# A change to a kernel

A Trainium2 kernel in Tile. Each change is traced through the code before it is run; then its result is given, and at the end why.

## The inputs

From the reference program:

~~~python
D_MODEL = 2048
BATCH = 1
SEQ = 256
DEPTH = 2
N_A_LAYERS = DEPTH // 2
N_B_LAYERS = DEPTH - N_A_LAYERS
SSM_GROUP = 16
SSM_GROUPS = D_MODEL // SSM_GROUP
SSM_STATE = 64
SCAN_CHUNK = 128
HEAD_DIM = 128
N_HEADS = D_MODEL // HEAD_DIM
DILATION_CFG = ((128, 1), (512, 4), (2048, 16))
N_GROUPS = len(DILATION_CFG)
ATTN_BLOCK = 128
D_FF = -(-8 * D_MODEL // (3 * 256)) * 256
EPS = 1e-6
kernel_name = 'yoco_s5_dilated_window_hybrid'
_drawn_inputs = setup_inputs
def setup_inputs(seed: int = 0) -> dict:
    key = jax.random.key(seed)
    ks = jax.random.split(key, 24)
    f32 = jnp.float32
    d = D_MODEL
    qkv_w = N_HEADS * HEAD_DIM
    nrm = lambda k, shape, scale: jax.random.normal(k, shape, f32) * scale
    n_idx = jnp.arange(SSM_STATE, dtype=f32)
    x = jax.random.normal(ks[0], (BATCH, SEQ, d), f32)
    mix_norm = 1.0 + nrm(ks[1], (DEPTH, d), 0.02)
    ffn_norm = 1.0 + nrm(ks[2], (DEPTH, d), 0.02)
    ssm_a_re = -0.5 + nrm(ks[3], (N_A_LAYERS, SSM_GROUPS, SSM_STATE), 0.01)
    ssm_a_im = math.pi * n_idx + nrm(ks[4], (N_A_LAYERS, SSM_GROUPS, SSM_STATE), 0.01)
    ssm_log_dt = jax.random.uniform(ks[5], (N_A_LAYERS, SSM_GROUPS), f32, math.log(1e-3), math.log(1e-1))
    ssm_b_re = nrm(ks[6], (N_A_LAYERS, SSM_GROUPS, SSM_STATE, SSM_GROUP), SSM_GROUP ** -0.5)
    ssm_b_im = nrm(ks[7], (N_A_LAYERS, SSM_GROUPS, SSM_STATE, SSM_GROUP), SSM_GROUP ** -0.5)
    ssm_c_re = nrm(ks[8], (N_A_LAYERS, SSM_GROUPS, SSM_GROUP, SSM_STATE), SSM_STATE ** -0.5)
    ssm_c_im = nrm(ks[9], (N_A_LAYERS, SSM_GROUPS, SSM_GROUP, SSM_STATE), SSM_STATE ** -0.5)
    ssm_d = nrm(ks[10], (N_A_LAYERS, d), 1.0)
    w_glu = nrm(ks[11], (N_A_LAYERS, d, 2 * d), d ** -0.5)
    kv_norm = 1.0 + nrm(ks[12], (d,), 0.02)
    w_kv = nrm(ks[13], (d, 2 * qkv_w), d ** -0.5)
    k_norm = 1.0 + nrm(ks[14], (HEAD_DIM,), 0.02)
    w_q = nrm(ks[15], (N_B_LAYERS, d, N_GROUPS * qkv_w), d ** -0.5)
    q_norm = 1.0 + nrm(ks[16], (N_B_LAYERS, N_GROUPS, HEAD_DIM), 0.02)
    w_o = nrm(ks[17], (N_B_LAYERS, qkv_w, d), qkv_w ** -0.5)
    w_gate_up = nrm(ks[18], (DEPTH, d, 2 * D_FF), d ** -0.5)
    w_down = nrm(ks[19], (DEPTH, D_FF, d), D_FF ** -0.5)
    return {'x': x, 'mix_norm': mix_norm, 'ffn_norm': ffn_norm,
            'ssm_a_re': ssm_a_re, 'ssm_a_im': ssm_a_im, 'ssm_log_dt': ssm_log_dt,
            'ssm_b_re': ssm_b_re, 'ssm_b_im': ssm_b_im, 'ssm_c_re': ssm_c_re, 'ssm_c_im': ssm_c_im,
            'ssm_d': ssm_d, 'w_glu': w_glu, 'kv_norm': kv_norm, 'w_kv': w_kv, 'k_norm': k_norm,
            'w_q': w_q, 'q_norm': q_norm, 'w_o': w_o, 'w_gate_up': w_gate_up, 'w_down': w_down}
def setup_inputs(seed=0):
    import zlib
    import numpy as np
    out = dict(_drawn_inputs(seed))
    spreads = {}
    factors = {'mix_norm': 5.224,
     'ffn_norm': 2.847,
     'ssm_a_re': 8.0,
     'kv_norm': 6.842,
     'k_norm': 8.0,
     'q_norm': 8.0}
    for name, (base, spread) in spreads.items():
        noise = np.random.default_rng([zlib.crc32(name.encode()), seed]).standard_normal(out[name].shape)
        drawn = base * np.exp(spread * noise) if base else spread * noise
        out[name] = jnp.asarray(drawn.astype(out[name].dtype))
    for name, factor in factors.items():
        out[name] = (out[name] * factor).astype(out[name].dtype)
    return out
~~~

## The kernel

This version passes the check below. Parts that the changes do not touch are left out, as marked.

~~~python
import itertools
import math
from contextlib import ExitStack
import numpy as np
import concourse.bacc as bacc
import concourse.bass as bass
import concourse.tile as tile
from concourse import bass_utils, mybir
from concourse._compat import with_exitstack
FP32 = mybir.dt.float32
F32R = mybir.dt.float32r
I32 = mybir.dt.int32
AF = mybir.ActivationFunctionType
ALU = mybir.AluOpType
AX = mybir.AxisListType
PSUM = bass.MemoryType.PSUM
P = 128
D = 2048
SEQ = 256
KT = 16
DFF = 5632
NF = DFF // 512
NH = 16
HD = 128
NG = 3
GI = 16
NS = 64
EPS = 1e-6
SM_SCALE = float(HD) ** -0.5
BIG = 1e30
MAGIC = 12582912.0
# ... lines 32 to 35 left out
TWO_PI_2 = 0.0019350051879882812
TWO_PI_3 = 2.0 * math.pi - TWO_PI_1 - TWO_PI_2
SIN_C = [-1.66666666e-01, 8.33333133e-03, -1.98408945e-04, 2.75266386e-06, -2.39095852e-08]
COS_C = [-4.99999995e-01, 4.16666407e-02, -1.38884035e-03, 2.47618853e-05, -2.60770891e-07]
EXP_C = [1.0 / math.factorial(k) for k in range(8)]
NW = 14
LEAD = 16
class InOrder:
    def __init__(self, tc, engine):
        self.tc, self.engine = tc, engine
    def __getattr__(self, name):
        call = getattr(self.engine, name)
        return lambda *a, **k: self.tc.keep_in_program_order(call(*a, **k))
class Net:
    def __init__(self, ctx, tc, io):
        self.ctx, self.tc, self.nc, self.io = ctx, tc, tc.nc, io
        nc = self.nc
        self.const = ctx.enter_context(tc.tile_pool(name="const", bufs=1))
        self.xres = ctx.enter_context(tc.tile_pool(name="xres", bufs=2))
        self.act = ctx.enter_context(tc.tile_pool(name="act", bufs=6))
        self.ps_mm = ctx.enter_context(tc.tile_pool(name="ps_mm", bufs=4, space=PSUM))
        self.ps_tr = ctx.enter_context(tc.tile_pool(name="ps_tr", bufs=2, space=PSUM))
        self.ps_ms = ctx.enter_context(tc.tile_pool(name="ps_ms", bufs=2, space=PSUM))
        self.ident = self.const.tile([P, P], FP32, name="ident")
        self.mhalf = self.const.tile([P, 8], FP32, name="mhalf")
        nc.gpsimd.memset(self.mhalf, -0.5)
        self.now, self.todo = 0, {}
    def alloc_x(self):
        t = [self.xres.tile([P, 4, 512], FP32, name="xr", tag="xr") for _ in range(2)]
        self.x = [[t[th][:, nb] for nb in range(4)] for th in range(2)]
    def act_tile(self):
        return self.act.tile([P, 8, 2, SEQ], F32R, name="actt", tag="actt")
    def act_raw(self, shape):
        return self.act.tile(shape, FP32, name="actr", tag="actt")
    def open_weights(self):
        tc = self.tc
        self.wraw = self.ctx.enter_context(tc.tile_pool(name="wraw", bufs=3, side="right", reuse_waits="tile"))
        self.wsp = self.ctx.enter_context(tc.tile_pool(name="wsp", bufs=3, side="right", reuse_waits="tile"))
    def load_chunk(self, src):
        raw = self.wraw.tile([P, 4, 512], FP32, name="raw")
        self.nc.sync.dma_start(out=raw, in_=src)
        return raw
    def split(self, raw, half, scalar=None, vector=None):
        r = raw[:, 2 * half:2 * half + 2]
        hi = self.wsp.tile([P, 2, 512], F32R, name="whi")
        lo = self.wsp.tile([P, 2, 512], F32R, name="wlo")
        (scalar or self.nc.scalar).copy(out=hi, in_=r)
        (vector or self.nc.vector).tensor_tensor(out=lo, in0=r, in1=hi.bitcast(FP32), op=ALU.subtract)
        return [(hi[:, k], lo[:, k]) for k in range(2)]
    def warm(self, n, src, tensor):
        ps = self.ps_tr.tile([P, P], FP32, name="tr")
        for _ in range(n):
            tensor.matmul(ps, lhsT=src, rhs=src, start=True, stop=True)
    def open_block(self, n):
        return [[self.ps_mm.tile([P, 512], FP32, name="mm") for _ in range(2)], 0, n]
    def products(self, blk, ws, lhs, tensor=None):
        ps, k, n = blk
        matmul = (tensor or self.nc.tensor).matmul
        for hi, lo in ws:
            a = lhs[k]
            for th in range(2):
                ts = slice(th * P, (th + 1) * P)
                matmul(ps[th], lhsT=a[:, 0, ts], rhs=hi, start=(k == 0), stop=False)
                matmul(ps[th], lhsT=a[:, 0, ts], rhs=lo, start=False, stop=False)
                matmul(ps[th], lhsT=a[:, 1, ts], rhs=hi, start=False, stop=(k == n - 1))
            k += 1
        blk[1] = k
    def feed(self, blk, src, lhs):
        raw = self.load_chunk(src)
        for ws in [self.split(raw, half) for half in range(2)]:
            self.products(blk, ws, lhs)
            for f in self.todo.pop(self.now, ()):
                f()
            self.now += 1
    def defer(self, n, f):
        self.todo.setdefault(self.now + n, []).append(f)
    def flush(self):
        for t in sorted(self.todo):
            for f in self.todo.pop(t):
                f()
    def block(self, srcs, lhs):
        blk = self.open_block(4 * len(srcs))
        for src in srcs:
            self.feed(blk, src, lhs)
        return blk[0]
    def residual(self, nb, ps, dst=None):
        nc = self.nc
        for th in range(2):
            nc.vector.tensor_tensor(out=(self.x[th][nb] if dst is None else dst[th]),
                                    in0=self.x[th][nb], in1=ps[th], op=ALU.add)
    def stats_begin(self):
        self.ss = [self.const.tile([P, 4], FP32, name=f"ss{th}", tag=f"ss{th}", bufs=2) for th in range(2)]
    def stats(self, work, nb):
        nc = self.nc
        for th in range(2):
            junk = work.tile([P, 512], FP32, name="junk")
            nc.scalar.activation(out=junk, in_=self.x[th][nb], func=AF.Square,
                                 accum_out=self.ss[th][:, nb:nb + 1])
    def stats_end(self):
        nc = self.nc
        rs = []
        for th in range(2):
            m = self.const.tile([P, 1], FP32, name=f"m{th}", tag=f"m{th}", bufs=2)
            r = self.const.tile([P, 1], FP32, name=f"r{th}", tag=f"r{th}", bufs=2)
            nc.vector.tensor_reduce(out=m, in_=self.ss[th], axis=AX.X, op=ALU.add)
            nc.vector.tensor_scalar(out=m, in0=m, scalar1=1.0 / D, scalar2=EPS, op0=ALU.mult, op1=ALU.add)
            nc.gpsimd.tensor_tensor(out=r, in0=m, in1=self.mhalf[:, 0:1], op=ALU.pow)
            rs.append(r)
        return rs
    def xT_part(self, nb, sets):
        nc = self.nc
        for kp in range(2):
            ps = self.ps_tr.tile([P, 2, SEQ], FP32, name="tr")
            for k in range(2):
                for th in range(2):
                    c = (2 * kp + k) * P
                    nc.tensor.transpose(out=ps[:, k, th * P:(th + 1) * P], in_=self.x[th][nb][:, c:c + P],
                                        identity=self.ident)
            for k in range(2):
                kt = 4 * nb + 2 * kp + k
                for gains, lhs in sets:
                    a, g = lhs[kt], gains[:, kt:kt + 1]
                    nc.scalar.activation(out=a[:, 0], in_=ps[:, k], func=AF.Copy, scale=g)
                    nc.vector.scalar_tensor_tensor(out=a[:, 1], in0=ps[:, k], scalar=g,
                                                   in1=a[:, 0].bitcast(FP32), op0=ALU.mult, op1=ALU.subtract)
    def new_lhs(self):
        t = [self.act_tile() for _ in range(2)]
        return [t[k // 8][:, k % 8] for k in range(KT)]
    def gain_tile(self, name):
        t = self.const.tile([P, KT], FP32, name=name)
        self.nc.sync.dma_start(out=t, in_=self.io[name])
        return t
    def s5_glu(self):
        tc, nc, io = self.tc, self.nc, self.io
        late = tc.alloc_tile_pool(name="s5late", bufs=1)
        early = tc.alloc_tile_pool(name="s5early", bufs=1, side="right")
        V = nc.vector
        T, A, G, W = (InOrder(tc, e) for e in (nc.tensor, nc.scalar, nc.gpsimd, nc.vector))
        xc = self.act_raw([P, 32, 2, 4, GI])
        spp = early.tile([P, 3, 64], FP32, name="spp")
        nc.sync.dma_start(out=spp, in_=io["sp"])
        ds = late.tile([P, 2, 64], FP32, name="ds")
        dmask = late.tile([P, GI], FP32, name="dmask")
        nc.sync.dma_start(out=ds, in_=io["dsk"])
        nc.sync.dma_start(out=dmask, in_=io["dmask"])
        pairs = early.tile([P, P], FP32, name="pairs")
# ... lines 182 to 184 left out
        bt = early.tile([P, 2, 64, GI], FP32, name="bt")
        gb = early.tile([P, 64, GI], FP32, name="gb")
# ... lines 187 to 189 left out
        masks = late.tile([P, 2], FP32, name="masks")
        nc.sync.dma_start(out=masks, in_=io["masks"])
        nc.sync.dma_start(out=self.ident, in_=io["ident"])
        ct = self.xres.tile([P, 2, 64, GI], FP32, name="ct", tag="xr")
        nc.sync.dma_start(out=ct, in_=io["c"])
        def tl(nm, n=64, dt=FP32):
            return early.tile([P, n], dt, name=nm)
        def ts(out, i, s1, s2, o0, o1=None):
            if o1 is None:
                V.tensor_scalar(out=out, in0=i, scalar1=s1, scalar2=None, op0=o0)
            else:
                V.tensor_scalar(out=out, in0=i, scalar1=s1, scalar2=s2, op0=o0, op1=o1)
        def stt(out, i, s, j, o0, o1):
            V.scalar_tensor_tensor(out=out, in0=i, scalar=s, in1=j, op0=o0, op1=o1)
        def tt(out, i, j, o, eng=None):
            (eng or V).tensor_tensor(out=out, in0=i, in1=j, op=o)
        def exp(out, x, nm):
            t, n, e = tl(nm + "t"), tl(nm + "n"), tl(nm + "e", 64, I32)
            ts(x, x, -87.0, 88.0, ALU.max, ALU.min)
            ts(t, x, LOG2E, MAGIC, ALU.mult, ALU.add)
            ts(n, t, -MAGIC, None, ALU.add)
            stt(x, n, -LN2_HI, x, ALU.mult, ALU.add)
            stt(x, n, -LN2_LO, x, ALU.mult, ALU.add)
            ts(e, n, float(2 ** 23), float(127 * 2 ** 23), ALU.mult, ALU.add)
            ts(t, x, EXP_C[7], None, ALU.mult)
            for k in range(6, 0, -1):
                stt(t, t, EXP_C[k], x, ALU.add, ALU.mult)
            stt(out, t, 1.0, e.bitcast(FP32), ALU.add, ALU.mult)
        ub = [self.act_raw([P, 16, 2, 2, NS])]
        mt = self.act_raw([P, 4, 64, GI])
        sts = [self.act_raw([P, NS, 2, 32]) for _ in range(2)]
        ub.append(self.act_raw([P, 16, 2, 2, NS]))
        G.memset(mt[:, 0:3], 0.0)
        for st in sts:
            G.memset(st[:, 0], 0.0)
        dsm = late.tile([P, 64, GI], FP32, name="dsm")
        def d_skip():
            tt(ds[:, 0], ds[:, 0], ds[:, 1], ALU.mult, G)
            tt(dsm, ds[:, 0].unsqueeze(2).broadcast_to([P, 64, GI]),
               dmask.unsqueeze(1).broadcast_to([P, 64, GI]), ALU.mult, G)
        ssc = early.tile([P, 2, 4], FP32, name="ssc")
        for q in range(2):
            for s in range(4):
                junk = early.tile([P, 32, GI], FP32, name="xjunk", tag="gt", bufs=3)
                A.activation(out=junk, in_=xc[:, 16 * q:16 * q + 16, :, s].rearrange("p j x i -> p (j x) i"),
                             func=AF.Square, accum_out=ssc[:, q, s:s + 1])
        ps = self.ps_ms.tile([P, 4], FP32, name="ms")
        for q in range(2):
            T.matmul(ps, lhsT=pairs, rhs=ssc[:, q], start=(q == 0), stop=(q == 1))
        rc = early.tile([P, 4], FP32, name="rc")
# ... lines 240 to 245 left out
        ang, q, sn, cs = tl("ang"), tl("q"), tl("sn"), tl("cs")
        tt(ang, li, dt, ALU.mult)
        ts(q, ang, 1.0 / (2.0 * math.pi), MAGIC, ALU.mult, ALU.add)
        ts(q, q, -MAGIC, None, ALU.add)
# ... lines 250 to 252 left out
        ts(ang, ang, 0.5, None, ALU.mult)
        tt(q, ang, ang, ALU.mult)
        for dst, cc in ((sn, SIN_C), (cs, COS_C)):
            ts(dst, q, cc[4], None, ALU.mult)
# ... lines 257 to 260 left out
        xr = tl("xr")
        ts(lr, spp[:, 0], -1e-4, None, ALU.min)
        tt(xr, lr, dt, ALU.mult)
        exp(mag, xr, "e2")
        lam = early.tile([P, 2, 64], FP32, name="lam")
        t1, t2 = tl("t1"), tl("t2")
        stt(t1, sn, 2.0, cs, ALU.mult, ALU.mult)
        tt(lam[:, 1], t1, mag, ALU.mult)
        stt(t2, sn, -2.0, sn, ALU.mult, ALU.mult)
        stt(lam[:, 0], t2, 1.0, mag, ALU.add, ALU.mult)
        def form(nm, z):
            f = late.tile([P, 2, 2, 64], FP32, name=nm)
            W.tensor_copy(out=f[:, 0, 0], in_=z[:, 0])
            W.tensor_copy(out=f[:, 1, 1], in_=z[:, 0])
            W.tensor_copy(out=f[:, 1, 0], in_=z[:, 1])
            W.tensor_scalar(out=f[:, 0, 1], in0=z[:, 1], scalar1=-1.0, scalar2=None, op0=ALU.mult)
            return f
        def cmul(out, f, z):
            pr = early.tile([P, 2, 2, 64], FP32, name="pr")
            tt(pr, f, z.unsqueeze(1).broadcast_to([P, 2, 2, 64]), ALU.mult, W)
            tt(out, pr[:, :, 0], pr[:, :, 1], ALU.add, W)
        pf = [form("pf1", lam)]
        W.tensor_scalar(out=rc, in0=ps, scalar1=1.0 / D, scalar2=EPS, op0=ALU.mult, op1=ALU.add)
        G.tensor_tensor(out=rc, in0=rc, in1=self.mhalf[:, 0:4], op=ALU.pow)
        pw = [lam]
        def power():
            k = len(pf) + 1
            z = early.tile([P, 2, 64], FP32, name=f"pw{k}")
            cmul(z, pf[0], pw[-1])
            pw.append(z)
            pf.append(form(f"pf{k}", z))
        gps = [early.tile([P, 2, 16, 4, GI], FP32, name=f"gp{qr}") for qr in range(4)]
        gpa = [self.ps_mm.tile([P, 16, GI], FP32, name="mm") for _ in range(2)]
        gpb = [early.tile([P, 16, GI], FP32, name=f"gpb{k}") for k in range(2)]
        tb2 = self.ps_mm.tile([P, 2, 2, 64], FP32, name="mm")
        tb = self.ps_mm.tile([P, 2, 2, 2, 64], FP32, name="mm")
        tabs = [tb[:, 0], tb[:, 1], tb2]
        def gain(qr):
            mo = 16 * qr
            tt(gps[qr][:, :, :, 3], bt[:, :, mo:mo + 16],
               gb[:, mo:mo + 16].unsqueeze(1).broadcast_to([P, 2, 16, GI]), ALU.mult, W)
        def scale_x(h):
            for s in range(4):
                v = xc[:, 16 * h:16 * h + 16, :, s].rearrange("p j x i -> p (j x) i")
                A.activation(out=v, in_=v, func=AF.Copy, scale=rc[:, s:s + 1])
        def build_u(h):
            for q4 in range(4):
                ps = (self.ps_tr.tile([P, 4, 2, NS], FP32, name="tr") if q4 < 2 else
                      self.ps_ms.tile([P, 4, 2, NS], FP32, name="ms"))
                for j in range(4):
                    for y in range(2):
                        src = xc[64 * h:64 * h + 64, 2 * (4 * q4 + j) + y].rearrange("p x s i -> p (x s i)")
                        T.transpose(out=ps[:, j, y], in_=src,
                                    identity=self.ident[64 * h:64 * h + 64, 64 * h:64 * h + 64])
                for xx in range(2):
                    A.activation(out=ub[h][:, 4 * q4:4 * q4 + 4, :, xx], in_=ps, func=AF.Copy,
                                 scale=masks[:, xx:xx + 1])
        def taps(qr):
            mo = 16 * qr
            g = gps[qr]
            for s in range(2, -1, -1):
                for r, pr in enumerate((gpa, gpb)):
                    for k in range(2):
                        tt(pr[k], tabs[2 - s][:, k, r, mo:mo + 16].unsqueeze(2).broadcast_to([P, 16, GI]),
                           g[:, r, :, 3], ALU.mult, W)
                for k in range(2):
                    tt(g[:, k, :, s], gpa[k], gpb[k], ALU.add, W)
        def taps_T(i):
            g, j2 = gps[i // 4], i % 4
            gtt = early.tile([P, 2, 2, P], FP32, name="gt", tag="gt", bufs=3)
            ps = self.ps_tr.tile([P, 2, 2, P], FP32, name="tr")
            for j in range(2):
                for ri in range(2):
                    T.transpose(out=ps[:, j, ri],
                                in_=g[:, ri, 4 * j2 + 2 * j:4 * j2 + 2 * j + 2].rearrange("p x s i -> p (x s i)"),
                                identity=self.ident)
            A.copy(out=gtt, in_=ps)
            return gtt
        def inject(i, gtt):
            qr, j2 = divmod(i, 4)
            st, mo = sts[qr // 2], 16 * (qr % 2)
            ps = self.ps_ms.tile([P, 2, 2, 2, NS], FP32, name="ms")
            for j in range(2):
                ju = (qr % 2) * 8 + 2 * j2 + j
                for ri in range(2):
                    for y in range(2):
                        T.matmul(ps[64 * y:64 * y + 64, j, ri],
                                 lhsT=gtt[:, j, ri, 64 * y:64 * y + 64],
                                 rhs=ub[qr // 2][:, ju, y].rearrange("p x c -> p (x c)"),
                                 start=True, stop=True)
            for j in range(2):
                m0 = mo + 4 * j2 + 2 * j
                A.copy(out=st[:, 1:64, :, m0:m0 + 2].rearrange("p c r m -> p r m c"),
                       in_=ps[:, j, :, :, 0:63])
        cp = late.tile([P, 2, 64, GI], FP32, name="cp")
        cf = late.tile([P, 2, 2, 64], FP32, name="cform")
        def coefs():
            den, nr = tl("den"), tl("nr")
            ni = lam[:, 1]
            yield lambda: tt(t1, lr, lr, ALU.mult, W)
            yield lambda: tt(t2, li, li, ALU.mult, W)
            yield lambda: W.tensor_scalar(out=nr, in0=lam[:, 0], scalar1=-1.0, scalar2=None, op0=ALU.add)
            yield lambda: tt(den, t1, t2, ALU.add, W)
            yield lambda: tt(t1, nr, lr, ALU.mult, W)
            yield lambda: tt(t2, ni, li, ALU.mult, W)
            yield lambda: W.reciprocal(out=den, in_=den)
            yield lambda: tt(t1, t1, t2, ALU.add, W)
            yield lambda: tt(t2, nr, li, ALU.mult, W)
            yield lambda: tt(cf[:, 0, 0], t1, den, ALU.mult, W)
            yield lambda: tt(t1, ni, lr, ALU.mult, W)
            yield lambda: W.tensor_scalar(out=cf[:, 1, 1], in0=cf[:, 0, 0], scalar1=-1.0, scalar2=None,
                                          op0=ALU.mult)
            yield lambda: tt(t1, t2, t1, ALU.subtract, W)
            yield lambda: tt(cf[:, 0, 1], t1, den, ALU.mult, W)
            yield lambda: W.tensor_copy(out=cf[:, 1, 0], in_=cf[:, 0, 1])
        def pair(out, f, src):
            pr = late.tile([P, 2, 16, GI], FP32, name="fpr", bufs=2)
            tt(pr, f.unsqueeze(3).broadcast_to([P, 2, 16, GI]), src, ALU.mult, G)
            tt(out, pr[:, 0], pr[:, 1], ALU.add, G)
        def build_c(qr):
            mo = 16 * qr
            for k in range(2):
                pair(cp[:, k, mo:mo + 16], cf[:, k, :, mo:mo + 16], ct[:, :, mo:mo + 16])
        def m_operand(qr, j4):
            m0 = 16 * qr + 8 * j4
            cb = early.tile([P, 2, 4, 2, 32], FP32, name="cb", tag="cb", bufs=2)
            src = cp[:, :, m0:m0 + 8].rearrange("p r (j x) o -> p r j (x o)", x=2)
            for y in range(2):
                A.activation(out=cb[:, :, :, y], in_=src, func=AF.Copy, scale=masks[:, y:y + 1])
            return cb
        def build_m(qr):
            cbs = [m_operand(qr, j4) for j4 in range(2)]
            ps = self.ps_ms.tile([P, 8, 2, 2, GI], FP32, name="ms")
            for j in range(8):
                for ri in range(2):
                    T.matmul(ps[:, j], lhsT=gps[qr][:, ri, 2 * j:2 * j + 2].rearrange("p x s i -> p (x s i)"),
                             rhs=cbs[j // 4][:, ri, j % 4].rearrange("p y c -> p (y c)"),
                             start=(ri == 0), stop=(ri == 1))
            return ps
        def store_m(qr, ps):
            mo = 16 * qr
            for xx in range(2):
                r = slice(64 * xx, 64 * xx + 64)
                tt(mt[r, 3, mo:mo + 16].rearrange("p (j y) o -> p j y o", y=2), ps[r, :, :, xx],
                   dsm[r, mo:mo + 16].rearrange("p (j y) o -> p j y o", y=2), ALU.add, W)
            for t in range(3):
                n = 16 * (t + 1)
                for xx in range(2):
                    nc.sync.dma_start(out=mt[64 * xx:64 * xx + n, t, mo:mo + 16],
                                      in_=mt[64 * xx + 64 - n:64 * xx + 64, 3, mo:mo + 16])
        def scan(h):
            st = sts[h]
            f, pr = tb[:, 0, h], tb[:, 1, h]
            f = f.rearrange("p k (r m) -> p k r m", r=2)
            pr = pr.rearrange("p k (r m) -> p k r m", r=2)
            for c in range(63):
                hh, v = st[:, c], st[:, c + 1]
                yield lambda: tt(pr, f, hh.unsqueeze(1).broadcast_to([P, 2, 2, 32]), ALU.mult, W)
                yield lambda: tt(v, v, pr[:, :, 0], ALU.add, W)
                yield lambda: tt(v, v, pr[:, :, 1], ALU.add, W)
        def run(*its):
            its = list(its)
            while its:
                for it in list(its):
                    op = next(it, None)
                    if op is None:
                        its.remove(it)
                    else:
                        op()
        def steps(n, *its):
            run(*[itertools.islice(it, 3 * n) for it in its])
        fds = {}
        def powers(qr):
            mo = 16 * qr
            for t in range(4):
                for k in range(2):
                    pair(fds[qr][:, t, k], pf[t][:, :, k, mo:mo + 16], cp[:, :, mo:mo + 16])
        def y_local(qr, pool, nm):
            pss = [pool.tile([P, 8, 4, GI], FP32, name=nm) for _ in range(2)]
            for jq in range(8):
                for y in range(2):
                    for xx in range(2):
                        T.matmul(pss[y][64 * xx:64 * xx + 64, jq],
                                 lhsT=ub[qr // 2][:, (qr % 2) * 8 + jq, y, xx],
                                 rhs=mt[:, :, 2 * (8 * qr + jq) + y],
                                 start=(jq == 0), stop=False, skip_group_check=True)
            return pss
        def y_state(qr, pss):
            st, mo = sts[qr // 2], 16 * (qr % 2)
            for jq in range(8):
                for ri in range(2):
                    for xx in range(2):
                        for y in range(2):
                            r = slice(64 * y, 64 * y + 64)
                            T.matmul(pss[y][64 * xx:64 * xx + 64, jq],
                                     lhsT=st[r, 0:64, ri, mo + 2 * jq + xx],
                                     rhs=fds[qr][r, :, ri, 2 * jq + xx],
                                     start=False, stop=(ri == 1), skip_group_check=True)
        def gelu(pss):
            gm = late.tile([P, 2, 4, 4, 2, GI], FP32, name="gm", tag="gm", bufs=2)
            for j4 in range(2):
                for y in range(2):
                    A.activation(out=gm[:, j4, :, :, y].rearrange("p t j o -> p j t o"),
                                 in_=pss[y][:, 4 * j4:4 * j4 + 4], func=AF.Gelu_apprx_tanh)
            return gm
        def y_T(qr, gm):
            for j4 in range(2):
                pt = self.ps_tr.tile([P, 4, 2, NS], FP32, name="tr")
                for t in range(4):
                    T.transpose(out=pt[:, t], in_=gm[:, j4, t].rearrange("p j y o -> p (j y o)"),
                                identity=self.ident)
                for xx in range(2):
                    a = lhs[4 * qr + 2 * j4 + xx]
                    hi = a[:, 0].rearrange("p (c t) -> p t c", t=4)
                    lo = a[:, 1].rearrange("p (c t) -> p t c", t=4)
                    A.copy(out=hi, in_=pt[:, :, xx])
                    tt(lo, pt[:, :, xx], hi.bitcast(FP32), ALU.subtract, W)
        power()
        gain(0)
        gain(1)
        power()
        gain(2)
        gain(3)
        power()
        run(coefs())
        for k in range(3):
            W.tensor_copy(out=tabs[k], in_=pf[k])
        for h in range(2):
            scale_x(h)
        for qr in range(4):
            build_c(qr)
        d_skip()
        fds = {qr: self.xres.tile([P, 4, 2, 16, GI], FP32, name="fdx", tag="xr") for qr in range(2)}
        for qr in range(2):
            powers(qr)
        build_u(0)
        taps(0)
        gtt = taps_T(0)
        for i in range(16):
            if i % 4 == 3 and i < 15:
                taps(i // 4 + 1)
            g0, gtt = gtt, taps_T(i + 1) if i < 15 else None
            inject(i, g0)
            if i == 6:
                build_u(1)
        fd = self.act_raw([P, 2, 4, 2, 16, GI])
        for qr in (2, 3):
            fds[qr] = fd[:, qr - 2]
            powers(qr)
        for h in range(2):
            W.tensor_copy(out=tb[:, 0, h].rearrange("p k (r m) -> p k r m", r=2),
                          in_=pf[3][:, :, :, 32 * h:32 * h + 32])
        sa, sb = scan(0), scan(1)
        steps(LEAD, sa)
        ms = {qr: build_m(qr) for qr in range(2)}
        for k, qr in enumerate(range(4)):
            steps((14, 5, 10, 5)[k], sa, sb)
            store_m(qr, ms[qr])
            if qr < 2:
                ms[qr + 2] = build_m(qr + 2)
        warm = late.tile([P, 1], FP32, name="warm")
        A.activation(out=warm, in_=masks[:, 0:1], func=AF.Gelu_apprx_tanh)
        early.release()
        self.open_weights()
        yl = {0: y_local(0, self.ps_ms, "ms"), 1: y_local(1, self.ps_tr, "tr")}
        steps(63 - LEAD - 34, sa, sb)
        ws = {}
        def prepare(c):
            raw = self.load_chunk(io["w_glu"][4, c])
            ws[c] = [self.split(raw, half, A, W) for half in range(2)]
        gtile = {}
        def channels(qr):
            if qr % 2 == 0:
                gtile[qr // 2] = self.act_tile()
                lhs.extend(gtile[qr // 2][:, k] for k in range(8))
            y_T(qr, gms[qr])
        lhs = []
        steps(4, sb)
        prepare(0)
        for qr in range(2):
            y_state(qr, yl[qr])
        gms = {qr: gelu(yl[qr]) for qr in range(2)}
        steps(8, sb)
        channels(0)
        gb0 = self.open_block(KT)
        for w in ws.pop(0):
            self.products(gb0, w, lhs, T)
        yl[2] = y_local(2, self.ps_ms, "ms")
        run(sb)
        prepare(1)
        channels(1)
        for w in ws.pop(1):
            self.products(gb0, w, lhs, T)
        y_state(2, yl[2])
        gms[2] = gelu(yl[2])
        yl[3] = y_local(3, self.ps_mm, "mm")
        y_state(3, yl[3])
        prepare(2)
        channels(2)
        gms[3] = gelu(yl[3])
        for w in ws.pop(2):
            self.products(gb0, w, lhs, T)
        prepare(3)
        channels(3)
        for w in ws.pop(3):
            self.products(gb0, w, lhs, T)
        late.release()
        with tc.tile_pool(name="glu", bufs=2, reuse_waits="tile") as work:
            gains = {n: self.gain_tile(n) for n in ("g_ffn0", "g_mix1", "g_kv", "g_ffn1")}
            self.alloc_x()
# ... lines 571 to 574 left out
            for nb in range(4):
                ps = gb0[0] if nb == 0 else self.block([io["w_glu"][4 + nb, c] for c in range(4)], lhs)
                sg = []
                for th in range(2):
                    s = work.tile([P, 512], FP32, name="sg", bufs=4)
                    nc.scalar.activation(out=s, in_=ps[th], func=AF.Sigmoid)
                    sg.append(s)
                ps = self.block([io["w_glu"][nb, c] for c in range(4)], lhs)
                for th in range(2):
                    nc.vector.tensor_tensor(out=sg[th], in0=ps[th], in1=sg[th], op=ALU.mult)
# ... lines 585 to 588 left out
                self.xT_part(nb, nxt)
            return [l for _, l in nxt], self.stats_end(), gains
    def ffn(self, layer, lhs, rs, nxt=None, out=None):
        nc, io = self.nc, self.io
        with self.tc.tile_pool(name=f"ffn{layer}", bufs=2, reuse_waits="tile") as work:
            rr = None
            for phase, fbs in enumerate((range(0, 6), range(6, NF))):
                hts = {}
                for f in fbs:
                    sg, hh = [], []
                    ps = self.block([io["w_gu"][layer, f, c] for c in range(4)], lhs)
                    for th in range(2):
                        s = work.tile([P, 512], FP32, name="sg", bufs=4)
                        nc.scalar.activation(out=s, in_=ps[th], func=AF.Silu, scale=rs[th])
                        sg.append(s)
                    ps = self.block([io["w_gu"][layer, NF + f, c] for c in range(4)], lhs)
                    for th in range(2):
                        nc.vector.scalar_tensor_tensor(out=sg[th], in0=ps[th], scalar=rs[th], in1=sg[th],
# ... lines 607 to 610 left out
                    for kp in range(2):
                        pt = self.ps_tr.tile([P, 2, SEQ], FP32, name="tr")
                        for k in range(2):
                            for th in range(2):
                                c = (2 * kp + k) * P
                                nc.tensor.transpose(out=pt[:, k, th * P:(th + 1) * P], in_=sg[th][:, c:c + P],
                                                    identity=self.ident)
                        k0 = 4 * (i % 2) + 2 * kp
                        nc.scalar.copy(out=ht[:, k0:k0 + 2, 0], in_=pt)
                        nc.vector.tensor_tensor(out=ht[:, k0:k0 + 2, 1], in0=pt,
                                                in1=ht[:, k0:k0 + 2, 0].bitcast(FP32), op=ALU.subtract)
                    for k in range(4):
                        hts[4 * i + k] = ht[:, 4 * (i % 2) + k]
                last = phase == 1
                if last and out is None:
                    self.stats_begin()
                    nxt = [(g, self.new_lhs()) for g in nxt]
                for nb in range(4):
                    ps = self.block([io["w_down"][layer, nb, f] for f in fbs], hts)
                    if last and out is not None:
                        for th in range(2):
                            o = work.tile([P, 512], FP32, name="o")
                            nc.vector.tensor_tensor(out=o, in0=self.x[th][nb], in1=ps[th], op=ALU.add)
                            nc.scalar.dma_start(out=out[th][:, nb * 512:(nb + 1) * 512], in_=o)
                    else:
                        self.residual(nb, ps)
                    if last and out is None:
                        self.stats(work, nb)
                        self.xT_part(nb, nxt)
            if out is None:
                return [l for _, l in nxt], self.stats_end()
    def attention(self, kvl, ql, rs, gain):
        nc, io, tc = self.nc, self.io, self.tc
        work = tc.alloc_tile_pool(name="attn", bufs=2, reuse_waits="tile")
        dm0 = work.tile([P, NG, P], FP32, name="dm0", bufs=1)
        dm1 = work.tile([P, NG, SEQ], FP32, name="dm1", bufs=1)
        hg = work.tile([P, 4], FP32, name="hg", bufs=1)
# ... lines 648 to 651 left out
        for th in range(2):
            t = work.tile([P, 1], FP32, name=f"r2{th}", bufs=1)
            nc.vector.tensor_scalar(out=t, in0=rs[th], scalar1=rs[th], scalar2=1.0 / HD, op0=ALU.mult, op1=ALU.mult)
            r2.append(t)
        def head_norm(ps):
            ssq = work.tile([P, 2, 4], FP32, name="ssq")
            sc = work.tile([P, 2, 4], FP32, name="sc")
            ns = []
            for th in range(2):
                sq = work.tile([P, 4, HD], FP32, name="sq", bufs=1)
# ... lines 662 to 666 left out
            for th in range(2):
                nc.vector.tensor_scalar(out=sc[:, th], in0=sc[:, th], scalar1=rs[th], scalar2=None, op0=ALU.mult)
                qs = work.tile([P, 4, HD], FP32, name="qs", bufs=2)
                nc.vector.tensor_tensor(out=qs, in0=ps[th].rearrange("p (h e) -> p h e", h=4),
                                        in1=sc[:, th].unsqueeze(2).broadcast_to([P, 4, HD]), op=ALU.mult)
                ns.append(qs)
            return ns
        def heads_T(ns, hp):
            pt = self.ps_tr.tile([P, 2, SEQ], FP32, name="tr")
            for hh in range(2):
                for th in range(2):
                    nc.tensor.transpose(out=pt[:, hh, th * P:(th + 1) * P], in_=ns[th][:, 2 * hp + hh],
                                        identity=self.ident)
            return pt
        kT = self.act_raw([P, NH, SEQ])
        vv = self.act_raw([P, 2, D])
        def k_T(ns, nb, hp):
            pt = heads_T(ns, hp)
            h = 4 * nb + 2 * hp
            nc.scalar.activation(out=kT[:, h:h + 2], in_=pt, func=AF.Copy, scale=hg[:, 3:4])
# ... lines 687 to 698 left out
        def q_T(ns, b, hp):
            pt = heads_T(ns, hp)
            if hp == 0:
                qT[b] = work.tile([P, 4, SEQ], FP32, name="qT", bufs=4)
            for k in range(2):
                u = 2 * hp + k
                g = (4 * b + u) % NG
                nc.scalar.activation(out=qT[b][:, u], in_=pt[:, k], func=AF.Copy, scale=hg[:, g:g + 1])
        def scores(h, th):
# ... lines 708 to 711 left out
            sc = work.tile([P, NG, n], FP32, name=f"s{th}", bufs=1)
            dm = dm0 if th == 0 else dm1
            if th == 0:
                pa = self.ps_tr.tile([P, NG, P], FP32, name="tr")
                pss = [pa[:, g] for g in range(NG)]
            else:
                pa = self.ps_ms.tile([P, 2, SEQ], FP32, name="ms")
                pb = self.ps_ms.tile([P, SEQ], FP32, name="ms")
# ... lines 720 to 726 left out
            mx = work.tile([P, 1], FP32, name="mx")
            nc.vector.tensor_reduce(out=mx, in_=sc.rearrange("p g n -> p (g n)"), axis=AX.X, op=ALU.max)
            nc.vector.tensor_scalar(out=mx, in0=mx, scalar1=-SM_SCALE, scalar2=None, op0=ALU.mult)
            z = work.tile([P, 1], FP32, name="z")
            nc.scalar.activation(out=sc, in_=sc, func=AF.Exp, scale=SM_SCALE, bias=mx, accum_out=z)
            nc.vector.reciprocal(out=z, in_=z)
            pr = work.tile([P, n], FP32, name=f"p{th}", bufs=2)
# ... lines 734 to 738 left out
        def p_T(h):
            pp = [pps.pop((h, th)) for th in range(2)]
            pt = self.ps_tr.tile([P, 3, P], FP32, name="tr")
            nc.tensor.transpose(out=pt[:, 0], in_=pp[0], identity=self.ident)
            nc.tensor.transpose(out=pt[:, 1], in_=pp[1][:, 0:P], identity=self.ident)
            nc.tensor.transpose(out=pt[:, 2], in_=pp[1][:, P:SEQ], identity=self.ident)
            pTs[h] = work.tile([P, 3, P], FP32, name="pT", bufs=1)
            nc.scalar.copy(out=pTs[h], in_=pt)
        def values(h):
            pT = pTs.pop(h)
            po = self.ps_ms.tile([P, SEQ], FP32, name="ms")
            nc.tensor.matmul(po, lhsT=vv[:, 0, h * HD:(h + 1) * HD], rhs=pT[:, 0:2].rearrange("p a b -> p (a b)"),
                             start=True, stop=False)
            nc.tensor.matmul(po[:, P:SEQ], lhsT=vv[:, 1, h * HD:(h + 1) * HD], rhs=pT[:, 2],
                             start=False, stop=True)
            a = oT[h]
            nc.scalar.copy(out=a[:, 0], in_=po)
            nc.vector.tensor_tensor(out=a[:, 1], in0=po, in1=a[:, 0].bitcast(FP32), op=ALU.subtract)
        NQ = NG * 4
# ... lines 758 to 777 left out
        for nb in range(4):
# ... lines 779 to 784 left out
            for th in range(2):
                junk = work.tile([P, 512], FP32, name="sq", tag="sq", bufs=1)
# ... lines 787 to 793 left out
def yoco_kernel(ctx: ExitStack, tc: tile.TileContext, io: dict):
    net = Net(ctx, tc, io)
    (l0,), rs, gains = net.s5_glu()
    (kvl, ql), rs = net.ffn(0, l0, rs, nxt=[gains["g_kv"], gains["g_mix1"]])
    l1, rs = net.attention(kvl, ql, rs, gains["g_ffn1"])
    net.ffn(1, l1, rs, out=io["out"])
def _chunks(w):
    k, n = w.shape
    return np.ascontiguousarray(w.reshape(k // 512, 4, P, n // 512, 512).transpose(3, 0, 2, 1, 4))
def _layouts(x, mix_norm, ffn_norm, ssm_a_re, ssm_a_im, ssm_log_dt, ssm_b_re, ssm_b_im, ssm_c_re, ssm_c_im,
# ... lines 804 to 806 left out
    def gmaj(a):
        r = a.reshape((32, 2, 2) + a.shape[1:])
        return r
    def pstate(a):
        return gmaj(a).transpose(1, 3, 0, 2).reshape(P, 64)
    ldt = np.broadcast_to(ssm_log_dt[0][:, None], (128, NS))
    sp = np.stack([pstate(ssm_a_re[0]), pstate(ssm_a_im[0]), pstate(ldt)], axis=1)
    def pb(a):
        return gmaj(a).transpose(1, 3, 0, 2, 4).reshape(P, 64, GI)
# ... lines 816 to 818 left out
    pairs = np.tile(np.eye(NS, dtype=f), (2, 2))
    gm = mix_norm[0].reshape(32, 2, 2, GI)
    gain_b = np.broadcast_to(gm.transpose(1, 0, 2, 3)[:, None], (2, NS, 32, 2, GI)).reshape(P, 64, GI)
    def xrow(a):
        r = a.reshape(32, 2, 2, GI).transpose(2, 3, 0, 1).reshape(2, 1, GI, 64)
        return np.broadcast_to(r, (2, 4, GI, 64)).reshape(P, 64)
# ... lines 825 to 837 left out
    def gv(v):
        return ca(v.reshape(KT, P).T)
# ... lines 840 to 850 left out
def kernel(**inputs):
    arrays = {k: np.ascontiguousarray(v) for k, v in _layouts(**{k: np.asarray(v) for k, v in inputs.items()}).items()}
    nc = bacc.Bacc("TRN2", target_bir_lowering=False, num_devices=1)
    io = {k: nc.dram_tensor(k, v.shape, FP32, kind="ExternalInput").ap() for k, v in arrays.items()}
    out = nc.dram_tensor("out", (2, P, D), FP32, kind="ExternalOutput")
    io["out"] = out.ap()
    with tile.TileContext(nc) as tc:
        yoco_kernel(tc, io)
    res = bass_utils.run_bass_kernel_spmd(nc, [arrays], core_ids=[0])
    return res.results[0]["out"].reshape(1, SEQ, D)
~~~

## The check

Each version is built for the chip and then run in the instruction-level simulator with its race detector on. The run must end, and the outputs must be finite and agree with the reference within bounds. A version can fail by a data race, a semaphore race, a deadlock, NaN or inf, wrong values, a read of memory that it has not written, or a refusal by the build. The simulator fills memory that was never written with NaN and refuses most reads of bytes that still belong to an earlier tile. Tile gives a tile its slot at its first write; tiles of one tag take their slots in the order in which the code first writes them, while other ready work may be reordered; a deadlock over slots is found when the kernel is built.

## Change 1, to the kernel above

~~~diff
--- before.py
+++ after.py
@@ -39,7 +39,7 @@
 COS_C = [-4.99999995e-01, 4.16666407e-02, -1.38884035e-03, 2.47618853e-05, -2.60770891e-07]
 EXP_C = [1.0 / math.factorial(k) for k in range(8)]
 NW = 14
-LEAD = 16
+LEAD = 20
 class InOrder:
     def __init__(self, tc, engine):
         self.tc, self.engine = tc, engine
@@ -321,10 +321,10 @@
             for s in range(2, -1, -1):
                 for r, pr in enumerate((gpa, gpb)):
                     for k in range(2):
-                        tt(pr[k], tabs[2 - s][:, k, r, mo:mo + 16].unsqueeze(2).broadcast_to([P, 16, GI]),
-                           g[:, r, :, 3], ALU.mult, W)
+                        yield lambda: tt(pr[k], tabs[2 - s][:, k, r, mo:mo + 16].unsqueeze(2)
+                                         .broadcast_to([P, 16, GI]), g[:, r, :, 3], ALU.mult, W)
                 for k in range(2):
-                    tt(g[:, k, :, s], gpa[k], gpb[k], ALU.add, W)
+                    yield lambda: tt(g[:, k, :, s], gpa[k], gpb[k], ALU.add, W)
         def taps_T(i):
             g, j2 = gps[i // 4], i % 4
             gtt = early.tile([P, 2, 2, P], FP32, name="gt", tag="gt", bufs=3)
@@ -445,9 +445,9 @@
                                  rhs=mt[:, :, 2 * (8 * qr + jq) + y],
                                  start=(jq == 0), stop=False, skip_group_check=True)
             return pss
-        def y_state(qr, pss):
+        def y_state(qr, pss, jqs=range(8)):
             st, mo = sts[qr // 2], 16 * (qr % 2)
-            for jq in range(8):
+            for jq in jqs:
                 for ri in range(2):
                     for xx in range(2):
                         for y in range(2):
@@ -463,28 +463,19 @@
                     A.activation(out=gm[:, j4, :, :, y].rearrange("p t j o -> p j t o"),
                                  in_=pss[y][:, 4 * j4:4 * j4 + 4], func=AF.Gelu_apprx_tanh)
             return gm
-        def y_T(qr, gm):
-            for j4 in range(2):
-                pt = self.ps_tr.tile([P, 4, 2, NS], FP32, name="tr")
-                for t in range(4):
-                    T.transpose(out=pt[:, t], in_=gm[:, j4, t].rearrange("p j y o -> p (j y o)"),
-                                identity=self.ident)
-                for xx in range(2):
-                    a = lhs[4 * qr + 2 * j4 + xx]
-                    hi = a[:, 0].rearrange("p (c t) -> p t c", t=4)
-                    lo = a[:, 1].rearrange("p (c t) -> p t c", t=4)
-                    A.copy(out=hi, in_=pt[:, :, xx])
-                    tt(lo, pt[:, :, xx], hi.bitcast(FP32), ALU.subtract, W)
         power()
         gain(0)
-        gain(1)
         power()
-        gain(2)
-        gain(3)
-        power()
-        run(coefs())
         for k in range(3):
             W.tensor_copy(out=tabs[k], in_=pf[k])
+        run(taps(0))
+        power()
+        for h in range(2):
+            W.tensor_copy(out=tb[:, 0, h].rearrange("p k (r m) -> p k r m", r=2),
+                          in_=pf[3][:, :, :, 32 * h:32 * h + 32])
+        for qr in range(1, 4):
+            gain(qr)
+        run(coefs())
         for h in range(2):
             scale_x(h)
         for qr in range(4):
@@ -494,11 +485,13 @@
         for qr in range(2):
             powers(qr)
         build_u(0)
-        taps(0)
+        sa, sb = scan(0), scan(1)
         gtt = taps_T(0)
         for i in range(16):
-            if i % 4 == 3 and i < 15:
-                taps(i // 4 + 1)
+            if i in (3, 7):
+                run(taps(i // 4 + 1))
+            if i == 11:
+                run(itertools.islice(sa, 18), taps(3))
             g0, gtt = gtt, taps_T(i + 1) if i < 15 else None
             inject(i, g0)
             if i == 6:
@@ -507,14 +500,11 @@
         for qr in (2, 3):
             fds[qr] = fd[:, qr - 2]
             powers(qr)
-        for h in range(2):
-            W.tensor_copy(out=tb[:, 0, h].rearrange("p k (r m) -> p k r m", r=2),
-                          in_=pf[3][:, :, :, 32 * h:32 * h + 32])
-        sa, sb = scan(0), scan(1)
-        steps(LEAD, sa)
+        steps(LEAD - 6, sa)
+        run(itertools.islice(sa, 1))
         ms = {qr: build_m(qr) for qr in range(2)}
         for k, qr in enumerate(range(4)):
-            steps((14, 5, 10, 5)[k], sa, sb)
+            steps((10, 5, 10, 5)[k], sa, sb)
             store_m(qr, ms[qr])
             if qr < 2:
                 ms[qr + 2] = build_m(qr + 2)
@@ -523,32 +513,56 @@
         early.release()
         self.open_weights()
         yl = {0: y_local(0, self.ps_ms, "ms"), 1: y_local(1, self.ps_tr, "tr")}
-        steps(63 - LEAD - 34, sa, sb)
+        steps(63 - LEAD - 30, sa, sb)
         ws = {}
         def prepare(c):
             raw = self.load_chunk(io["w_glu"][4, c])
             ws[c] = [self.split(raw, half, A, W) for half in range(2)]
-        gtile = {}
-        def channels(qr):
-            if qr % 2 == 0:
+        gtile, lhs = {}, []
+        def turn(qr, j4):
+            if qr % 2 == 0 and j4 == 0:
                 gtile[qr // 2] = self.act_tile()
                 lhs.extend(gtile[qr // 2][:, k] for k in range(8))
-            y_T(qr, gms[qr])
-        lhs = []
+            pt = self.ps_tr.tile([P, 4, 2, NS], FP32, name="tr")
+            for t in range(4):
+                T.transpose(out=pt[:, t], in_=gms[qr][:, j4, t].rearrange("p j y o -> p (j y o)"),
+                            identity=self.ident)
+            for xx in range(2):
+                hi = lhs[4 * qr + 2 * j4 + xx][:, 0].rearrange("p (c t) -> p t c", t=4)
+                A.copy(out=hi, in_=pt[:, :, xx])
+            return pt
+        def low(qr, j4, pt):
+            for xx in range(2):
+                a = lhs[4 * qr + 2 * j4 + xx]
+                hi = a[:, 0].rearrange("p (c t) -> p t c", t=4)
+                lo = a[:, 1].rearrange("p (c t) -> p t c", t=4)
+                tt(lo, pt[:, :, xx], hi.bitcast(FP32), ALU.subtract, W)
+        def turns(qr):
+            for j4 in range(2):
+                low(qr, j4, turn(qr, j4))
+        y_state(0, yl[0])
+        gms = {0: gelu(yl[0])}
+        y_state(1, yl[1], range(4))
         steps(4, sb)
         prepare(0)
-        for qr in range(2):
-            y_state(qr, yl[qr])
-        gms = {qr: gelu(yl[qr]) for qr in range(2)}
-        steps(8, sb)
-        channels(0)
+        steps(4, sb)
+        pts = [turn(0, j4) for j4 in range(2)]
+        y_state(1, yl[1], range(4, 8))
+        gms[1] = gelu(yl[1])
+        for j4 in range(2):
+            low(0, j4, pts[j4])
+        steps(3, sb)
+        prepare(1)
         gb0 = self.open_block(KT)
-        for w in ws.pop(0):
-            self.products(gb0, w, lhs, T)
+        w0 = ws.pop(0)
+        self.products(gb0, w0[0], lhs, T)
+        pts = [turn(1, j4) for j4 in range(2)]
+        self.products(gb0, w0[1], lhs, T)
+        steps(3, sb)
+        for j4 in range(2):
+            low(1, j4, pts[j4])
+        run(sb)
         yl[2] = y_local(2, self.ps_ms, "ms")
-        run(sb)
-        prepare(1)
-        channels(1)
         for w in ws.pop(1):
             self.products(gb0, w, lhs, T)
         y_state(2, yl[2])
@@ -556,12 +570,12 @@
         yl[3] = y_local(3, self.ps_mm, "mm")
         y_state(3, yl[3])
         prepare(2)
-        channels(2)
+        turns(2)
         gms[3] = gelu(yl[3])
         for w in ws.pop(2):
             self.products(gb0, w, lhs, T)
         prepare(3)
-        channels(3)
+        turns(3)
         for w in ws.pop(3):
             self.products(gb0, w, lhs, T)
         late.release()
~~~

### Trace

1. The hunks, in the diff's order.
   - `LEAD` goes from 16 to 20.
   - `taps` becomes a generator of lambdas. It touches `gpa` and `tabs` (tag "mm", PSUM), plus `gpb` and `gps`.
   - `y_state` gains `jqs`, with the same banks and indices.
   - `y_T` is removed. It reappears split into `turn` (T transposes and A copies) and `low` (W subtracts), on tag "tr".
   - `gain` calls move, the `tabs` copies move ahead, `run(taps(0))` follows, and the `pf[3]` copy into `tb[:, 0, h]` moves up before `taps(1..3)`.
   - `sa, sb` are created earlier, and 18 ops of `sa` are interleaved with `taps(3)`.
   - The step counts change: `LEAD - 6`, one extra op, `(10, 5, 10, 5)`, and `63 - LEAD - 30`.
   - The tail is reordered: `y_state(0)`, `gelu`, half of `y_state(1)`, `turn(0, *)`, the other half, `gelu`, `low`, and `prepare(1)` ahead of the products.
   - `channels(2)` and `channels(3)` become `turns(2)` and `turns(3)`.

2. Late binding in the `taps` lambdas. They close over `k`, `r`, `s` and `pr`. `run` does `op = next(it, None)` and then `op()` before the next `next`, so each lambda sees its own values. `run` is defined before the first `run(taps(0))`. In `run(itertools.islice(sa, 18), taps(3))` the two generators alternate, and each is called while paused at its own yield. Nothing is wrong here.

3. Is `pf[3]` present when copied? `pf` starts with one entry. Two `power()` calls make three, which is enough for `tabs[0..2]`. The third call makes `pf[3]` before `in_=pf[3][...]`. `gain(0)` precedes `run(taps(0))`, and `gain(1..3)` precede the loop. All writers come first.

4. Scan counts. A scan has 63*3 = 189 ops.
   - `sa`: 18 + 14*3 + 1 = 61, then 30*3 gives 151. `steps(13)` asks for 39 and finds 38, so it ends at 189.
   - `sb`: 90 + 39 = 129, then 12, 12, 9 and 9 give 171, and `run(sb)` finishes it.
   - The extra single op shifts the interleave of `sa` but not its own order on W.
   - `y_state(0)` reads `sts[0]` after `sa` is complete. `y_state(2)` comes after `run(sb)`.
   - The 18 early ops at i = 11 read `sts[0]` columns 0 to 6, whose injections are i = 0..7, already issued. The counts hold.

5. Does anything still read `tb` after the early `pf[3]` copy? The definitions are `tabs = [tb[:, 0], tb[:, 1], tb2]`, with `tb` of shape [P, 2, 2, 2, 64]. The copy to `tb[:, 0, h]` for h = 0 and 1 covers all 2*2*64 elements of `tb[:, 0]`, which is all of `tabs[0]`. `run(taps(1))` at i = 3 then executes s = 2 with `tabs[0][:, k, r, 16:32]`. For k = 0, r = 0 it should read lam's real part for m = 16..31. Flat position 16..31 of h = 0, k = 0 holds `pf[3][:, 0, 0, 16:32]`, the fourth power. The same tap is wrong for qr = 1, 2 and 3. In addition, the scan's `pr = tb[:, 1, h]` with h = 0 overwrites half of `tabs[1]` during `taps(3)`. Tile orders these accesses, so they are not a race. They give finite wrong `gps` values for three quarters of the groups, which feed both `inject` and `build_m`. This is an F finding if the build succeeds.

6. Slots of tag "tr". The pool is `tile_pool(name="ps_tr", bufs=2, space=PSUM)`. `yl = {..., 1: y_local(1, self.ps_tr, "tr")}` makes `pss` of two tiles [P, 8, 4, GI]. Each is 512 fp32 = 2 KiB, one bank, so `yl[1]` holds both slots. Its matmuls write both tiles on T.
   The new tail then runs in this order:
   - `y_state(1, yl[1], range(4))`
   - `pts = [turn(0, j4) for j4 in range(2)]`
   - `y_state(1, yl[1], range(4, 8))`
   - `gms[1] = gelu(yl[1])`

   `turn(0, 0)` takes `pt = self.ps_tr.tile([P, 4, 2, NS], FP32, name="tr")`, the third live tile of a two-slot tag. Its first write is `T.transpose(out=pt[:, 0], ...)`.

7. Can that transpose get a slot? It needs the release of `yl[1][0]`. That release depends on every accessor, the T matmuls for jq = 4..7 and the A activations in `gelu(yl[1])` included. Those matmuls come after the transpose in the code. Both go through `T = InOrder(tc, nc.tensor)`, whose wrapper calls `self.tc.keep_in_program_order(...)`. The scheduler therefore may not move jq = 4..7 ahead. The cycle is: transpose waits for the release, the release waits for the matmuls of jq 4..7, and those wait for the transpose.

8. Could another tile free a "tr" slot? Earlier "tr" tiles from `build_u` and `taps_T` must already be gone for `yl[1]` to have two slots. `yl[0]` sits in `ps_ms`, so `gms = {0: gelu(yl[0])}` frees only "ms" slots. The old code ran `y_state(1)` and `gelu(yl[1])` before `channels(0)`, which broke exactly this dependence. No way out remains, and the scheduling order of other engines does not matter.

9. The remaining slot questions.
   - Tag "mm": `gpa` x2, `tb2` and `tb` fill four slots. At `gb0`, the `gpa` tiles and `tb2` are finished while `tb` is still used by `sb`, so two free slots suffice. `yl[3]` comes after `run(sb)`, when `tb` is free.
   - `wsp` has 3 slots for each of `whi` and `wlo`. `prepare(0)` and `prepare(1)` want 4. The fourth write waits for `products(gb0, w0[0], ...)`. That needs `low(0, 0)` and the A copies of `turn(0, 0)`, both earlier on W and A, so no cycle arises.
   - `turn(1, *)` follows `low(0, *)`, which precedes it on W, so the "tr" slots turn over there.

10. Accumulation of the split `y_state`. The jq = 0..3 and 4..7 matmuls use `start=False` on disjoint columns of banks that `y_local` opened, so the split changes no sum.

11. Weighing. Two faults are found. The overwrite of `tabs[0]` before `taps(1..3)` gives wrong values, but only if the kernel can be built and run. The "tr" cycle holds on every schedule, because one in-order T stream places the transpose before the matmuls that must free its bank. It is met while slots are assigned at build, before any value is computed. The forecast is a deadlock over the slots of `ps_tr`.

Verdict before the run: it deadlocks (chance of passing: 2 in 100).

### Result

The version deadlocked.

~~~text
DeadlockException: Deadlock detected!
Tile tr_1529 (needed by I-1530, InstMatmult from kernel.py::48) is waiting for a slot of tag 'tr' (without tag= or offset=, a tile's tag is its name) of pool 'ps_tr' (bufs=2); all of that tag's slots are held by tr_1282, tr_1283.
Tile xr_2022 (needed by I-2027, InstDMACopy from kernel.py::587) is waiting for a slot of tag 'xr' (without tag= or offset=, a tile's tag is its name) of pool 'xres' (bufs=2); all of that tag's slots are held by fdx_346, xr_2021.
Tile raw_2039 (needed by I-2040, InstDMACopy from kernel.py::76) is waiting for a slot of tag 'raw' (without tag= or offset=, a tile's tag is its name) of pool 'wraw' (bufs=3); all of that tag's slots are held by raw_1593, raw_1899, raw_1957.
If the tiles on a line above must be live at the same time, raise bufs= for their tag or give some of them another tag.
  line 871, in kernel: with tile.TileContext(nc) as tc:
~~~

## Trying a fix

Steps 6 to 8 found it: `tr_1529`, needed by I-1530, is `pt` of `turn(0, 0)`; `tr_1282` and `tr_1283` are `yl[1]`, filling `bufs=2`. The turns must follow `gelu(yl[1])`. Step 5's overwrite of `tb` also needs separate storage for `scan(0)` and a later copy for `scan(1)`.

~~~diff
--- before.py
+++ after.py
@@ -293,7 +293,8 @@
         gpa = [self.ps_mm.tile([P, 16, GI], FP32, name="mm") for _ in range(2)]
         gpb = [early.tile([P, 16, GI], FP32, name=f"gpb{k}") for k in range(2)]
-        tb2 = self.ps_mm.tile([P, 2, 2, 64], FP32, name="mm")
+        tb2 = self.ps_mm.tile([P, 2, 2, 2, 64], FP32, name="mm")
         tb = self.ps_mm.tile([P, 2, 2, 2, 64], FP32, name="mm")
-        tabs = [tb[:, 0], tb[:, 1], tb2]
+        tabs = [tb[:, 0], tb[:, 1], tb2[:, 0]]
+        scr = [tb2[:, 1], tb[:, :, 1]]
         def gain(qr):
             mo = 16 * qr
@@ -411,5 +412,5 @@
         def scan(h):
             st = sts[h]
-            f, pr = tb[:, 0, h], tb[:, 1, h]
+            f, pr = scr[h][:, 0], scr[h][:, 1]
             f = f.rearrange("p k (r m) -> p k r m", r=2)
             pr = pr.rearrange("p k (r m) -> p k r m", r=2)
@@ -471,7 +472,6 @@
         run(taps(0))
         power()
-        for h in range(2):
-            W.tensor_copy(out=tb[:, 0, h].rearrange("p k (r m) -> p k r m", r=2),
-                          in_=pf[3][:, :, :, 32 * h:32 * h + 32])
+        W.tensor_copy(out=scr[0][:, 0].rearrange("p k (r m) -> p k r m", r=2),
+                      in_=pf[3][:, :, :, 0:32])
         for qr in range(1, 4):
             gain(qr)
@@ -501,4 +501,6 @@
             fds[qr] = fd[:, qr - 2]
             powers(qr)
+        W.tensor_copy(out=scr[1][:, 0].rearrange("p k (r m) -> p k r m", r=2),
+                      in_=pf[3][:, :, :, 32:64])
         steps(LEAD - 6, sa)
         run(itertools.islice(sa, 1))
@@ -547,7 +549,7 @@
         prepare(0)
         steps(4, sb)
-        pts = [turn(0, j4) for j4 in range(2)]
         y_state(1, yl[1], range(4, 8))
         gms[1] = gelu(yl[1])
+        pts = [turn(0, j4) for j4 in range(2)]
         for j4 in range(2):
             low(0, j4, pts[j4])
~~~

`gelu(yl[1])` now precedes both turns, so both "tr" slots can be freed. `tb2` grows to 512 fp32, exactly one bank: the third table plus factor and product of `scan(0)`. `scan(1)` gets its half of `tb` only after `taps(3)`. The risks are `tb2` living until `sa` ends, while `gb0` needs just the two `gpa` slots, and a further slot cycle behind the first. Both look unlikely, so a pass is expected. Chance of passing: 88 in 100.

The patched version passed the check.

The pass confirms that the build no longer stops and that the values agree; the patched version was not run on a chip. The patch cures the fault and gives up placing `turn(0, *)` between the halves of `y_state(1)`. "The turns must follow `gelu(yl[1])`" is too strong: `pt` of `turn(0, *)` could come from `ps_ms`, whose slots `gelu(yl[0])` ends using. This is read from the code. The `tb2`, `scr` and copy hunks were not tested alone.

## Why change 1 failed

The rule comes from the code and the message: an in-order stream must not need a slot when every slot of that tag is released only after later instructions of the same stream. Before the change, both `y_state` calls and both `gelu` calls came before `channels(0)`.

The second rule is that a table may be overwritten only after its last read. Before the change, the `pf[3]` copy and the scans stood after the last `taps` call.

On a chip. The build stops while the instructions are being ordered, so no program exists and nothing reaches a chip.

The trace in hindsight. The forecast of a deadlock was right, and steps 6 to 8 decided it.

Step 9 is false in one phrase, "which precedes it on W": `turn` issues only `T.transpose` and `A.copy`, so `low(0, *)` precedes it in the code but not on a shared queue.

The scan counts recount correctly: `sa` 61, 151, 189; `sb` 90, 129, 171.

Step 5's second fault, the early `pf[3]` copy over `tabs[0]`, stands in the printed code, but no run shows its effect: the build stopped first. The patched version does not have it. `scan(0)` works in `tb2[:, 1]`, outside all three tables, and the copy for `scan(1)` into `tb` comes after `taps(3)`.

To carry over. When the use of a tile, such as a PSUM accumulation, is split and new work on the same in-order engine is put between its halves, check that the new work's tile tag has a slot that is released without the second half. When a copy or any other write is moved earlier into a tile that also serves as a table, list the table's remaining reads.
